# A change to a kernel

A Trainium2 kernel in Tile. Each change is traced through the code before it is run; then its result is given, and at the end why.

## The inputs

From the reference program:

~~~python
D_MODEL = 1024
BATCH = 1
SEQ = 1024
DEPTH = 1
N_META = 16
BLOCK = 128
ATTN_WIDTH = D_MODEL // 2
ATTN_HEADS = 8
ATTN_HEAD_DIM = ATTN_WIDTH // ATTN_HEADS
LRU_WIDTH = D_MODEL // 2
LRU_HEADS = 8
LRU_HEAD_DIM = LRU_WIDTH // LRU_HEADS
CONV_WIDTH = 4
LRU_C = 8.0
MIX_WIDTH = ATTN_WIDTH + LRU_WIDTH
IN_COLS = 3 * ATTN_WIDTH + 2 * LRU_WIDTH
PEER_HEADS = 8
PEER_KEY_DIM = 256
PEER_HALF = PEER_KEY_DIM // 2
N_KEYS = 128
N_EXPERTS = N_KEYS * N_KEYS
PEER_TOPK = 16
DEEPNORM_ALPHA = (2.0 * DEPTH) ** 0.25
DEEPNORM_BETA = (8.0 * DEPTH) ** -0.25
NORM_EPS = 1e-5
kernel_name = "hymba_sb_rglru_peer_deepnorm"
_first_inputs = setup_inputs
_narrow_inputs = setup_inputs
~~~

The reference program's inputs, by name, type and shape:

~~~text
x: float32 [1, 1024, 1024]
meta_tokens: float32 [16, 1024]
ln_emb_g: float32 [1024]
ln_emb_b: float32 [1024]
w_in: float32 [1, 1024, 2560]
conv_w: float32 [1, 4, 512]
conv_b: float32 [1, 512]
gate_a_w: float32 [1, 8, 64, 64]
gate_a_b: float32 [1, 512]
gate_x_w: float32 [1, 8, 64, 64]
gate_x_b: float32 [1, 512]
lru_lambda: float32 [1, 512]
attn_norm_g: float32 [1, 512]
lru_norm_g: float32 [1, 512]
w_out: float32 [1, 1024, 1024]
ln1_g: float32 [1, 1024]
ln1_b: float32 [1, 1024]
peer_query_w: float32 [1, 1024, 8, 256]
peer_sub_keys: float32 [1, 8, 2, 128, 128]
peer_down: float32 [1, 16384, 1024]
peer_up: float32 [1, 16384, 1024]
ln2_g: float32 [1, 1024]
ln2_b: float32 [1, 1024]
~~~

## The kernel

This version passes the check below. Parts that the changes do not touch are left out, as marked.

~~~python
from contextlib import ExitStack
import concourse.bass as bass
import concourse.tile as tile
from concourse import mybir
from concourse._compat import with_exitstack
from concourse.masks import make_identity
F32 = mybir.dt.float32
F32R = mybir.dt.float32r
BF16 = mybir.dt.bfloat16
I32 = mybir.dt.int32
U32 = mybir.dt.uint32
AF = mybir.ActivationFunctionType
ALU = mybir.AluOpType
AX = mybir.AxisListType
PSUM = bass.MemoryType.PSUM
DRAM = bass.MemoryType.DRAM
P = 128
NM = 16
S = 1024
T = NM + S
D = 1024
KC = D // P
NT = S // P
NB = NT + 1
AW = 512
H = 8
TOPK = 16
NSLOT = H * TOPK
NKEYS = 128
EPS = 1e-5
ALPHA = 2.0 ** 0.25
NEG = -1e30
LOWEST = -3.4e38
ST = 2
HY = 1
DT = NT - ST
DF = DT - HY
ND = DT * P
NF = DF * P
NS = ST * P
GB = 32
NGB = ND // GB
GI = 4
GLB = 2
GC = 4
LNB = ((0, 3), (3, 6), (6, 9))
PF = 5
HPF = 5
HDW = 3
OHX = 2
TXB = 2
RW = 1
GEB = 1
SP0 = 0.05
SPF = 0.95
ACT_G = 5
POOL_G = 2
AE = ACT_G + POOL_G
NCH = NKEYS
TCH = ((0, 272), (272, 656), (656, T))
XE = 2
RAQ = {i: 1 + (i > 7) for i in range(1, 16)}
RAG = (2, 2, 2, 2, 3, 3)
RAM = {7: 2}
RA = sum(RAM.values()) + sum(RAQ.values()) + sum(RAG)
RAS = sorted([1 + 4 * i for i in range(min(RA, 32))] + [2 + 4 * i for i in range(RA - 32)])
@with_exitstack
def layer_kernel(ctx, tc, x, meta, vecs, chan, lnc, w_in, gate_w, w_out, wq, skT, down, downT, up, out, dbg=None):
    nc = tc.nc
    V, A, G, PE = nc.vector, nc.scalar, nc.gpsimd, nc.tensor
    SY = nc.sync
    dram = ctx.enter_context(tc.tile_pool(name="dram", bufs=1, space=DRAM))
    small = ctx.enter_context(tc.tile_pool(name="small", bufs=2))
    constx = ExitStack()
    const = constx.enter_context(tc.tile_pool(name="const", bufs=1, side="right"))
    ah_d = dram.tile([S, D], F32, name="ah_d")
    xh_d = dram.tile([S, D], F32, name="xh_d")
    al_d = dram.tile([KC, P, S], F32, name="al_d")
    ge_d = dram.tile([RA, P, NF], F32, name="ge_d")
    qx_d = dram.tile([16, P, NS], F32, name="qx_d")
    Gd = dram.tile([NGB, NCH // GI, P, GI * GB], F32, name="Gd")
    ones = const.tile([P, 1], F32, name="ones")
    G.memset(ones, 1.0)
    ch = const.tile([P, 4, 10], F32, name="ch")
    SY.dma_start(ch, chan)
    lc = const.tile([P, 4, KC], F32, name="lc")
    SY.dma_start(lc, lnc)
    rrl = const.tile([P, NT], F32, name="rrl")
    ident = const.tile([P, P], F32, name="ident")
    make_identity(nc, ident)
    def transpose(o, i):
        n = i.shape[0]
        PE.transpose(o, i, ident[:n, :n])
    def pin(i):
        tc.keep_in_program_order(i)
    class Pinned:
        def __getattr__(self, name):
            return lambda *a, **k: pin(getattr(V, name)(*a, **k))
    W = Pinned()
    def load_vec(pool, i, name):
        t = pool.tile([P, D], F32, name=name, tag=name)
        SY.dma_start(t, vecs[i].partition_broadcast(P))
        return t
    def split(hi, lo, src):
        A.activation(hi, src, AF.Copy)
        V.tensor_tensor(lo, src, hi.bitcast(F32), op=ALU.subtract)
    def mm3(o, lh, ll, rh, rl, start, stop, **kw):
        PE.matmul(o, ll, rh, start=start, stop=False, **kw)
        PE.matmul(o, lh, rh, start=False, stop=False, **kw)
        PE.matmul(o, lh, rl, start=False, stop=stop, **kw)
    def rsqrt_small(y, v, n, w, tag, small=small):
        s = small.tile([P, w], F32, name=tag + "s", tag=tag + "s")
        t = small.tile([P, w], F32, name=tag + "t", tag=tag + "t")
        A.activation(s[:n], v, AF.Sqrt)
        V.reciprocal(y, s[:n])
        V.tensor_tensor(t[:n], y, y, op=ALU.mult)
        V.tensor_tensor(t[:n], t[:n], v, op=ALU.mult)
        V.tensor_scalar(t[:n], t[:n], -0.5, 1.5, op0=ALU.mult, op1=ALU.add)
        V.tensor_tensor(y, y, t[:n], op=ALU.mult)
    def layer_norm(o, xt, n, g, b, beng, parts=1, done=None):
        st = small.tile([P, 2, 6], F32, name="lnst", tag="lnst")
        mv = small.tile([P, 2], F32, name="lnmv", tag="lnmv")
        ve = small.tile([P, 1], F32, name="lnve", tag="lnve")
        rs = small.tile([P, 1], F32, name="lnrs", tag="lnrs")
        nm = small.tile([P, 1], F32, name="lnnm", tag="lnnm")
        for i in range(2):
            V.bn_stats(st[:n, i, :], xt[:n, i * 512:(i + 1) * 512])
        V.bn_aggr(mv[:n], st[:n])
        V.tensor_scalar(ve[:n], mv[:n, 1:2], EPS, None, op0=ALU.add)
        rsqrt_small(rs[:n], ve[:n], n, 1, "lnr")
        V.scalar_tensor_tensor(nm[:n], mv[:n, 0:1], -1.0, rs[:n], op0=ALU.mult, op1=ALU.mult)
        for i in range(parts):
            cs = slice(i * D // parts, (i + 1) * D // parts)
            A.activation(o[:n, cs], xt[:n, cs], AF.Identity, bias=nm[:n], scale=rs[:n])
            if g is None:
                continue
            V.tensor_tensor(o[:n, cs], o[:n, cs], g[:n, cs], op=ALU.mult)
            beng.tensor_tensor(o[:n, cs], o[:n, cs], b[:n, cs], op=ALU.add)
            if done:
                done(cs)
    def transpose_split(hT, c0, src, n, pool, wk):
        for g4 in range(2):
            pt = pool.tile([P, 4, P], F32, name="tr")
            for c in range(4):
                cc = g4 * 4 + c
                transpose(pt[:, c, :n], src[:n, cc * P:(cc + 1) * P])
            tm = wk.tile([P, 4, P], F32, name="tm")
            for c in range(4):
                cc = g4 * 4 + c
                A.activation(tm[:, c, :n], pt[:, c, :n], AF.Identity, bias=lc[:, 3, cc:cc + 1], scale=lc[:, 2, cc:cc + 1])
            cs = slice(g4 * 4, g4 * 4 + 4)
            split(hT[0][:, cs, c0:c0 + n], hT[1][:, cs, c0:c0 + n], tm[:, :, :n])
    mixc = ExitStack()
    mpx = ExitStack()
    with ExitStack() as c1:
        hctx = ExitStack()
        hp = hctx.enter_context(tc.tile_pool(name="hp", bufs=1, side="right", reuse_waits="tile"))
        ap = c1.enter_context(tc.tile_pool(name="ap", bufs=1, reuse_waits="tile"))
        hT = [hp.tile([P, KC, T], F32R, name=f"hT{i}") for i in range(2)]
        wp = hctx.enter_context(tc.tile_pool(name="wp", bufs=2, side="right", reuse_waits="tile"))
        raws, slabs = {}, {}
        XR, GR = 3 * AW, 3 * AW + 512
# ... lines 163 to 166 left out
        def load_w(col):
            while col not in raws:
                c = raw_order.pop(0)
                raws[c] = wp.tile([P, KC, P], F32, name="wraw")
                SY.dma_start(raws[c], w_in[:, :, c:c + P])
            return raws.pop(col)
        def prep_slab():
            if slab_order:
                col = slab_order.pop(0)
                raw = load_w(col)
                wh = wp.tile([P, KC, P], F32R, name="wh")
                wl = wp.tile([P, KC, P], F32R, name="wl")
                split(wh, wl, raw)
                slabs[col] = (wh, wl)
        pps = c1.enter_context(tc.tile_pool(name="pps", bufs=2, space=PSUM, reuse_waits="tile"))
        xpx = ExitStack()
        xp = xpx.enter_context(tc.tile_pool(name="xp", bufs=2, side="right", reuse_waits="tile"))
        pre = set([XR] + slab_order[:-1])
        def pieces(col, use):
            if col in pre:
                prep_slab()
            wh, wl = slabs.pop(col)
            for a, b in TCH:
                ps = pps.tile([P, 512], F32, name="pp")
                for c in range(KC):
                    mm3(ps[:, :b - a], wh[:, c], wl[:, c], hT[0][:, c, a:b], hT[1][:, c, a:b], c == 0, c == KC - 1)
                use(a, b, ps[:, :b - a])
                yield
        def project(col, use):
            for _ in pieces(col, use):
                pass
        def conv_in(i):
            xr = xp.tile([P, 3 + T], F32, name="xr")
            G.memset(xr[:, :3], 0.0)
            return xr, pieces(XR + i * P, lambda a, b, ps: A.activation(xr[:, 3 + a:3 + b], ps, AF.Copy))
        with ExitStack() as c2:
            ga = c2.enter_context(tc.tile_pool(name="ga", bufs=1, reuse_waits="tile"))
            lw = c2.enter_context(tc.tile_pool(name="lw", bufs=3, reuse_waits="tile"))
            tps = c2.enter_context(tc.tile_pool(name="tps", bufs=4, space=PSUM, reuse_waits="tile"))
            mv9 = ga.tile([P, NT + 1, 2], F32, name="mv9")
            ve9 = ga.tile([P, NT + 1], F32, name="ve9")
            rs9 = ga.tile([P, NT + 1], F32, name="rs9")
            nm9 = ga.tile([P, NT + 1], F32, name="nm9")
            V.memset(mv9, 1.0)
            xts = []
            for j in range(NT + 1):
                n = NM if j == 0 else P
                xt = lw.tile([P, D], F32, name="xt", bufs=NT + 1)
                SY.dma_start(xt[:n], meta if j == 0 else x[(j - 1) * P:j * P, :])
                xts.append(xt)
            prep_slab()
            convs = {i: conv_in(i) for i in range(XE)}
            for bi, (j0, j1) in enumerate(LNB):
                for j in range(j0, j1):
                    n = NM if j == 0 else P
                    st = small.tile([P, 2, 6], F32, name="lnst", tag="lnst")
                    for i in range(2):
                        V.bn_stats(st[:n, i, :], xts[j][:n, i * 512:(i + 1) * 512])
                    V.bn_aggr(mv9[:n, j], st[:n])
                js = slice(j0, j1)
                V.tensor_scalar(ve9[:, js], mv9[:, js, 1], EPS, None, op0=ALU.add)
                rsqrt_small(rs9[:, js], ve9[:, js], P, j1 - j0, f"ln{bi}", ga)
                V.scalar_tensor_tensor(nm9[:, js], mv9[:, js, 0], -1.0, rs9[:, js], op0=ALU.mult, op1=ALU.mult)
                for j in range(j0, j1):
                    n = NM if j == 0 else P
                    A.activation(xts[j][:n], xts[j][:n], AF.Identity, bias=nm9[:n, j:j + 1], scale=rs9[:n, j:j + 1])
                    if j > 0:
                        G.dma_start(xh_d[(j - 1) * P:j * P, :], xts[j])
                c0 = 0 if j0 == 0 else NM + (j0 - 1) * P
                w = NM + (j1 - 1) * P - c0
                for c in range(KC):
                    pt = tps.tile([P, 512], F32, name="tr")
                    o = 0
                    for j in range(j0, j1):
                        n = NM if j == 0 else P
                        transpose(pt[:, o:o + n], xts[j][:n, c * P:(c + 1) * P])
                        o += n
                    tm = lw.tile([P, 3 * P], F32, name="tm")
                    A.activation(tm[:, :w], pt[:, :w], AF.Identity, bias=lc[:, 1, c:c + 1], scale=lc[:, 0, c:c + 1])
                    hi, lo = hT[0][:, c, c0:c0 + w], hT[1][:, c, c0:c0 + w]
                    if c % 2:
                        V.tensor_copy(hi, tm[:, :w])
                    else:
                        A.activation(hi, tm[:, :w], AF.Copy)
                    V.tensor_tensor(lo, tm[:, :w], hi.bitcast(F32), op=ALU.subtract)
                for xr, gen in convs.values():
                    next(gen)
        with ExitStack() as c2:
            vt = ap.tile([P, NB, AW], F32, name="vt")
            with ExitStack() as c3:
                lr = c3.enter_context(tc.tile_pool(name="lr", bufs=1, reuse_waits="tile"))
                l2 = c3.enter_context(tc.tile_pool(name="l2", bufs=2, reuse_waits="tile"))
                gps = c3.enter_context(tc.tile_pool(name="gps", bufs=3, space=PSUM, reuse_waits="tile"))
                mps = c3.enter_context(tc.tile_pool(name="mps", bufs=1, space=PSUM, reuse_waits="tile"))
                sp8 = lr.tile([P, 4], F32, name="sp8")
                nsp8 = lr.tile([P, 4], F32, name="nsp8")
                t0 = lr.tile([P, 4], F32, name="t0")
                t1 = lr.tile([P, 4], F32, name="t1")
                t2 = lr.tile([P, 4], F32, name="t2")
                t3 = lr.tile([P, 4], F32, name="t3")
                lam = ch[:, :, 7]
                def softplus():
                    A.activation(t0, lam, AF.Abs)
                    A.activation(t0, t0, AF.Exp, scale=-1.0)
                    V.tensor_scalar(t1, t0, 2.0, None, op0=ALU.add)
                    V.reciprocal(t1, t1)
                    V.tensor_tensor(t1, t0, t1, op=ALU.mult)
                    V.tensor_tensor(t2, t1, t1, op=ALU.mult)
                    V.memset(t3, 1.0 / 19.0)
                    for kk in (17, 15, 13, 11, 9, 7, 5, 3, 1):
                        V.tensor_tensor(t3, t3, t2, op=ALU.mult)
                        V.tensor_scalar(t3, t3, 1.0 / kk, None, op0=ALU.add)
                    V.tensor_tensor(t3, t3, t1, op=ALU.mult)
                    V.tensor_scalar(t0, lam, -1.0, 0.0, op0=ALU.mult, op1=ALU.max)
                    V.scalar_tensor_tensor(sp8, t3, 2.0, t0, op0=ALU.mult, op1=ALU.add)
                    V.tensor_scalar(sp8, sp8, 8.0, None, op0=ALU.mult)
                    V.tensor_scalar(nsp8, sp8, -1.0, None, op0=ALU.mult)
                ys = [lr.tile([P, T], F32, name=f"y{i}") for i in range(4)]
                rs_ = [lr.tile([P, T], F32, name=f"r{i}") for i in range(4)]
                ts_ = [lr.tile([P, T], F32, name=f"t_{i}") for i in range(4)]
                def lru_in(i):
                    y = ys[i]
                    xr, gen = convs.pop(i) if i in convs else conv_in(i)
                    for _ in gen:
                        pass
                    V.tensor_scalar(y, xr[:, 3:], ch[:, i, 3:4], ch[:, i, 4:5], op0=ALU.mult, op1=ALU.add)
                    for kk in range(3):
                        V.scalar_tensor_tensor(y, xr[:, kk:kk + T], ch[:, i, kk:kk + 1], y, op0=ALU.mult, op1=ALU.add)
                def lru_gates(i):
                    y = ys[i]
                    ig = l2.tile([P, T], F32, name="ig")
                    for gi, gt in ((0, rs_[i]), (1, ig)):
                        gw = l2.tile([P, P], F32, name=f"gw{gi}")
# ... lines 300 to 302 left out
                        for a, b in TCH:
                            ps = gps.tile([P, 512], F32, name="gp")
# ... lines 305 to 308 left out
                def values_w(half):
                    vh = [lr.tile([P, KC, 256], F32R, name=f"v{m}") for m in range(2)]
                    for c4 in range(2):
                        raw = load_w(2 * AW + half * 256 + c4 * P)
                        cs = slice(c4 * P, c4 * P + P)
                        split(vh[0][:, :, cs], vh[1][:, :, cs], raw)
                    return vh
                def values(half, vh):
                    for b in range(NB):
                        t0 = 0 if b == 0 else NM + (b - 1) * P
                        ps = pps.tile([P, 512], F32, name="pp")
                        for c in range(KC):
                            mm3(ps[:, :256], hT[0][:, c, t0:t0 + P], hT[1][:, c, t0:t0 + P], vh[0][:, c], vh[1][:, c], c == 0, c == KC - 1)
                        m = NM if b == 0 else P
                        A.activation(vt[:m, b, half * 256:half * 256 + 256], ps[:m, :256], AF.Copy)
                lru_in(0)
# ... lines 325 to 338 left out
                for i in range(4):
                    sq = l2.tile([P, T], F32, name="ig")
# ... lines 341 to 345 left out
                ms = mps.tile([P, NT], F32, name="ms")
                ggs = []
                def lru_sum(i):
                    for j in range(NT):
                        PE.matmul(ms[:, j:j + 1], ggs[i][:, j * P:(j + 1) * P], ones,
                                  start=(i == 0 and j == 0), stop=(i == 3), skip_group_check=True)
                for i in range(4):
                    gg = l2.tile([P, T], F32, name="gg", bufs=2)
# ... lines 354 to 362 left out
                mv = small.tile([P, NT], F32, name="msv")
# ... lines 364 to 366 left out
            kp = c2.enter_context(tc.tile_pool(name="kp", bufs=2, reuse_waits="tile"))
            wk = c2.enter_context(tc.tile_pool(name="awk", bufs=2, reuse_waits="tile"))
            zps = c2.enter_context(tc.tile_pool(name="zps", bufs=2, space=PSUM, reuse_waits="tile"))
            trps = c2.enter_context(tc.tile_pool(name="trps0", bufs=2, space=PSUM, reuse_waits="tile"))
            pops = c2.enter_context(tc.tile_pool(name="pops", bufs=2, space=PSUM, reuse_waits="tile"))
            evn = [0]
            wch = {}
            identb = kp.tile([P, P], BF16, name="identb", bufs=1)
            V.tensor_copy(identb, ident)
            mask = kp.tile([P, P], BF16, name="mask", bufs=1)
            G.memset(mask, 0.0)
            G.affine_select(out=mask, in_=mask, compare_op=ALU.is_gt, fill=NEG, base=0, pattern=[[-1, P]], channel_multiplier=1)
            def load_wo(c, wr, mp):
                raw = wr.tile([P, D], F32, name="raw")
                SY.dma_start(raw, w_out[c * P:(c + 1) * P, :])
                wh = mp.tile([P, D], F32R, name=f"woh{c}")
                wl = mp.tile([P, D], F32R, name=f"wol{c}")
                gcol = ch[:, c % 4, 8 + c // 4:9 + c // 4]
                A.activation(wh, raw, AF.Copy, scale=gcol)
                V.scalar_tensor_tensor(wl, raw, gcol, wh.bitcast(F32), op0=ALU.mult, op1=ALU.subtract)
                wch[c] = (wh, wl)
            def att_a(u):
# ... lines 389 to 394 left out
                for e in range(2):
                    rows = slice(64 * e, 64 * e + 64)
                    be = wk.tile([P, T], F32, name=f"be{e}")
                    om = wk.tile([P, T + 1], F32, name="om")
                    for a in range(0, ns, step):
                        b = min(ns, a + step)
                        z = zps.tile([P, 512], F32, name="z")
# ... lines 402 to 414 left out
            def att_b(u, bes):
                p, j, KS, kl, QS = u
                nb = j + 2
                po = pops.tile([P, P], F32, name="po")
                aTs = []
                for e in range(2):
                    be = bes[e]
                    aT = wk.tile([P, NB, P], F32, name=f"aT{e}")
                    for b0 in range(0, nb, 4):
                        f = min(nb - b0, 4)
                        pt = trps.tile([P, 4, P], F32, name="tr")
# ... lines 426 to 442 left out
                ao = wk.tile([P, P], F32, name="ao")
                A.activation(ao, po, AF.Copy)
                A.dma_start(al_d[p][:, j * P:(j + 1) * P], ao)
            def pair(p, res):
                kh = kp.tile([P, T], F32R, name="kh", bufs=1)
                kl = kp.tile([P, T], F32R, name="kl")
                qh = kp.tile([P, S], F32R, name="qh", bufs=1)
                ql = kp.tile([P, S], F32R, name="ql", bufs=1)
                KS = [kp.tile([P, T], F32R, name=f"KS{e}") for e in range(2)]
                QS = [kp.tile([P, S], F32R, name=f"QS{e}") for e in range(2)]
# ... lines 453 to 456 left out
                def use(a, b, ps):
                    a2 = max(a, NM)
                    A.activation(qh[:, a2 - NM:b - NM], ps[:, a2 - a:], AF.Copy, scale=0.125)
                    V.scalar_tensor_tensor(ql[:, a2 - NM:b - NM], ps[:, a2 - a:], 0.125, qh[:, a2 - NM:b - NM].bitcast(F32), op0=ALU.mult, op1=ALU.subtract)
                yield from pieces(p * P, use)
                for e in range(2):
                    r, o = slice(64 * e, 64 * e + 64), slice(64 - 64 * e, 128 - 64 * e)
                    G.dma_start(QS[e][r], qh[r])
                    G.dma_start(QS[e][o], ql[r])
                res.append((KS, kl, QS))
            def mixed(c, j, sq=None):
                ml = wr.tile([P, 4, P], F32R, name="ml")
                mh = wo.tile([P, 4, P], F32R, name="mh")
                al = ml.bitcast(F32)
                SY.dma_start(al, al_d[c:c + 4, :, j * P:(j + 1) * P].rearrange("c p t -> p c t"))
                if sq is not None:
                    A.activation(sq, al, AF.Square)
                split(mh, ml, al)
                return mh, ml
            def lru_mix(j):
                mh, ml = mixed(4, j)
                hr = wr.tile([P, D], F32, name="raw")
# ... lines 479 to 481 left out
                for hf in range(2):
                    cs = slice(hf * 512, hf * 512 + 512)
                    ps = pps.tile([P, 512], F32, name="pp")
                    for c in range(4):
                        wh, wl = wch[4 + c]
                        mm3(ps, mh[:, c], ml[:, c], wh[:, cs], wl[:, cs], c == 0, c == 3)
                    V.scalar_tensor_tensor(hr[:, cs], ps, rrl[:, j:j + 1], hr[:, cs], op0=ALU.mult, op1=ALU.add)
                SY.dma_start(ah_d[j * P:(j + 1) * P, :], hr)
            prev = None
            res = []
            for _ in pair(0, res):
                pass
            for p in range(4):
                cur = res.pop()
                gen = pair(p + 1, res) if p < 3 else iter(())
                for j in range(NT):
                    u = (p, j, *cur)
                    bes = att_a(u)
                    if prev is not None:
                        att_b(*prev)
                    prev = (u, bes)
                    next(gen, None)
                    if p == 2 and j == 6:
                        hctx.close()
                        wr = mixc.enter_context(tc.tile_pool(name="wr", bufs=2, side="right", reuse_waits="tile"))
                        wo = mixc.enter_context(tc.tile_pool(name="wo", bufs=2, side="right", reuse_waits="tile"))
                        mp = mixc.enter_context(tc.tile_pool(name="mp", bufs=1, side="right", reuse_waits="tile"))
                        mpa = mpx.enter_context(tc.tile_pool(name="mpa", bufs=1, side="right", reuse_waits="tile"))
# ... lines 510 to 513 left out
                    if p == 2 and j >= 6:
                        for c in (4, 5) if j == 6 else (6, 7):
                            load_wo(c, wr, mpa)
                    if p == 3:
# ... lines 518 to 521 left out
    main = ctx.enter_context(tc.tile_pool(name="main", bufs=1, reuse_waits="tile"))
    acc = main.tile([P, DT, D], F32, name="acc")
    h1s = main.tile([P, ST, D], F32, name="h1s")
    idx = main.tile([P, ST, NSLOT], I32, name="idx")
    gws = main.tile([P, ST, NSLOT], F32, name="gws")
    hTd = [main.tile([P, KC, NF], F32R, name=f"hTd{i}") for i in range(2)]
    h1 = [acc[:, i] for i in range(DT)] + [h1s[:, i] for i in range(ST)]
    def mix_out(h1, hTd, hTs):
        with mixc as c1:
            wm = c1.enter_context(tc.tile_pool(name="wm", bufs=2, side="right", reuse_waits="tile"))
            zps = c1.enter_context(tc.tile_pool(name="zps", bufs=3, space=PSUM, reuse_waits="tile"))
            trps = c1.enter_context(tc.tile_pool(name="trps", bufs=2, space=PSUM, reuse_waits="tile"))
            sps = c1.enter_context(tc.tile_pool(name="sps", bufs=1, space=PSUM, reuse_waits="tile"))
            def prep(j):
                sq = wm.tile([P, 4, P], F32, name="sq", bufs=1)
                mh, ml = mixed(0, j, sq)
                SY.dma_start(h1[j], ah_d[j * P:(j + 1) * P, :])
                mv = wm.tile([P, 1], F32, name="mva")
                rra = wm.tile([P, 1], F32, name="rra")
                ss = sps.tile([P, 1], F32, name="ss")
                for c in range(4):
                    PE.matmul(ss, sq[:, c], ones, start=(c == 0), stop=(c == 3))
                V.tensor_scalar(mv, ss, 1.0 / AW, EPS, op0=ALU.mult, op1=ALU.add)
                rsqrt_small(rra, mv, P, 1, "ra", wm)
                return mh, ml, rra
            def body(j, mh, ml, rra):
                for hf in range(2):
                    cs = slice(hf * 512, hf * 512 + 512)
                    ps = zps.tile([P, 512], F32, name="z")
                    for c in range(4):
                        wh, wl = wch[c]
                        mm3(ps, mh[:, c], ml[:, c], wh[:, cs], wl[:, cs], c == 0, c == 3)
                    V.scalar_tensor_tensor(h1[j][:, cs], ps, rra, h1[j][:, cs], op0=ALU.mult, op1=ALU.add)
                layer_norm(h1[j], h1[j], P, None, None, None)
            def tail(j):
                hT, jj = (hTd, j) if j < DF else (hTs, j - DF)
                transpose_split(hT, jj * P, h1[j], P, trps, wm)
                G.tensor_tensor(h1[j], h1[j], g1, op=ALU.mult)
                G.tensor_tensor(h1[j], h1[j], b1, op=ALU.add)
            nxt = prep(0)
            g1 = load_vec(mp, 2, "eg")
# ... lines 563 to 573 left out
    def topk_pools(c1, n, wb, side):
        tk = c1.enter_context(tc.tile_pool(name=f"tk{n}", bufs=1, side=side, reuse_waits="tile"))
        tkw = c1.enter_context(tc.tile_pool(name=f"tkw{n}", bufs=wb, side=side, reuse_waits="tile"))
        iotb = tk.tile([P, n, TOPK, TOPK], BF16, name=f"iotb{n}")
        G.iota(iotb, pattern=[[0, n], [1, TOPK], [0, TOPK]], base=0, channel_multiplier=0, allow_small_or_imprecise_dtypes=True)
        return tk, tkw, iotb
    def topk_scores(tkw, sps, sk, qsrc, n, sbb):
        sbs = []
        for j0 in range(0, n, 4):
            js = range(j0, min(n, j0 + 4))
            sc = sps.tile([P, 4, P], F32, name="sc")
            for j in js:
                PE.matmul(sc[:, j - j0], qsrc[:, j * P:(j + 1) * P], sk, start=True, stop=True)
            sb = tkw.tile([P, min(n, 4), P], F32, name="sb", bufs=sbb)
            A.activation(sb[:, :len(js)], sc[:, :len(js)], AF.Copy)
            sbs.append(sb)
        return sbs
    def topk1(W, tkw, sbs, n, v16, i16, between=None):
        for j in range(n):
            if between:
                between()
            s1 = sbs[j // 4][:, j % 4]
            s2 = tkw.tile([P, P], F32, name="s2")
            W.max(out=v16[:, j, 0:8], in_=s1)
            W.max_index(out=i16[:, j, 0:8], in_max=v16[:, j, 0:8], in_values=s1)
            W.match_replace(out=s2, in_to_replace=v16[:, j, 0:8], in_values=s1, imm_value=LOWEST)
            W.max(out=v16[:, j, 8:16], in_=s2)
            W.max_index(out=i16[:, j, 8:16], in_max=v16[:, j, 8:16], in_values=s2)
    def topk_cand(tkw, n, vv):
        cand = tkw.tile([P, n, 80], F32, name="cand", bufs=1)
        v1, v2 = vv[:, 0], vv[:, 1]
        G.tensor_tensor(cand[:, :, 0:16], v2, v1[:, :, 0:1].broadcast_to([P, n, 16]), op=ALU.add)
        G.tensor_tensor(cand[:, :, 16:72].rearrange("p n (a b) -> p n a b", b=8),
                        v1[:, :, 1:8].unsqueeze(3).broadcast_to([P, n, 7, 8]),
                        v2[:, :, 0:8].unsqueeze(2).broadcast_to([P, n, 7, 8]), op=ALU.add)
        G.tensor_tensor(cand[:, :, 72:80], v1[:, :, 8:16], v2[:, :, 0:1].broadcast_to([P, n, 8]), op=ALU.add)
        return cand
    def topk_pos(W, tkw, n, cand, tv):
        pos = tkw.tile([P, n, TOPK], U32, name="pos")
        for j in range(n):
            cf = cand[:, j]
            c2 = tkw.tile([P, 80], F32, name="c2")
# ... lines 616 to 620 left out
        rc = tkw.tile([P, 2, n, TOPK], U32, name="rc")
        W.tensor_scalar(rc[:, 0], pos, 3, None, op0=ALU.logical_shift_right)
        W.tensor_scalar(rc[:, 1], pos, 7, None, op0=ALU.bitwise_and)
        rf = tkw.tile([P, 2, n, TOPK], F32, name="rf")
        W.tensor_copy(rf, rc)
        ec = tkw.tile([P, n, TOPK], F32, name="ec")
        a0 = tkw.tile([P, n, TOPK], F32, name="a0")
        ab = tkw.tile([P, 2, n, TOPK], BF16, name="ab")
# ... lines 629 to 635 left out
    def topk_look(W, tkw, iotb, n, ab, ii, selo, G, ohb):
        ib = tkw.tile([P, 2, n, TOPK], BF16, name="ib")
        W.tensor_copy(ib, ii)
        for half in range(2):
            oh = tkw.tile([P, n, TOPK, TOPK], BF16, name="oh", bufs=ohb)
            W.tensor_tensor(oh, ab[:, half].unsqueeze(2).broadcast_to([P, n, TOPK, TOPK]), iotb[:, :n], op=ALU.is_equal)
            G.tensor_tensor(oh, oh, ib[:, half].unsqueeze(3).broadcast_to([P, n, TOPK, TOPK]), op=ALU.mult)
            G.tensor_tensor(oh[:, :, 0:8], oh[:, :, 0:8], oh[:, :, 8:16], op=ALU.add)
            G.tensor_tensor(oh[:, :, 0:4], oh[:, :, 0:4], oh[:, :, 4:8], op=ALU.add)
            G.tensor_tensor(oh[:, :, 0:2], oh[:, :, 0:2], oh[:, :, 2:4], op=ALU.add)
            G.tensor_tensor(selo[half], oh[:, :, 0], oh[:, :, 1], op=ALU.add)
    def queries(hTd, hTs, zps, sps, pool, tkw, iotb, tv, sel):
        pieces = [(hTd, 0, NF // 2, 0), (hTd, NF // 2, NF, 0), (hTs, 0, S - NF, NF)]
        back = [None]
        def second(h, vv, ii):
            cand = topk_cand(tkw, DT, vv)
            yield
            ab = topk_pos(V, tkw, DT, cand, tv[:, h])
            yield
            hs = slice(h * TOPK, (h + 1) * TOPK)
            topk_look(V, tkw, iotb, DT, ab, ii, [sel[:, half, :, hs] for half in range(2)], V if h == H - 1 else G, 2)
            yield
        def step():
            if back[0] is not None:
                next(back[0])
        slab = [load_slab(wq[:, :, :P])]
        for h in range(H):
            vv = tkw.tile([P, 2, DT, TOPK], F32, name="vv")
            ii = tkw.tile([P, 2, DT, TOPK], U32, name="ii")
            sk = pool.tile([P, 2, P], F32, name="sk")
# ... lines 666 to 669 left out
            for half in range(2):
                hh = 2 * h + half
                wh, wl = slab.pop()
                qt = pool.tile([P, S], F32, name="qt")
                for hT, a, b, o in pieces:
                    ps = zps.tile([P, 512], F32, name="z")
# ... lines 676 to 697 left out
    def softmax(n, tv, gw, tkw):
        te = tkw.tile([P, H, n, TOPK], F32, name=f"te{n}", tag="te", bufs=1)
        sm = tkw.tile([P, H, n], F32, name=f"sm{n}", tag="sm", bufs=1)
        V.tensor_tensor(te, tv, tv[:, :, :, 0:1].broadcast_to([P, H, n, TOPK]), op=ALU.subtract)
        A.activation(te, te, AF.Exp)
        V.tensor_reduce(sm, te, axis=AX.X, op=ALU.add)
        V.reciprocal(sm, sm)
        V.tensor_tensor(gw.rearrange("p n (h k) -> p h n k", h=H), te, sm.unsqueeze(3).broadcast_to([P, H, n, TOPK]), op=ALU.mult)
    tr = ctx.enter_context(tc.tile_pool(name="trw", bufs=2, reuse_waits="tile"))
    dn = ctx.enter_context(tc.tile_pool(name="dn", bufs=2, reuse_waits="tile"))
    pA = ExitStack()
    dps1 = pA.enter_context(tc.tile_pool(name="dps1", bufs=1, space=PSUM, reuse_waits="tile"))
    ddn = {}
    HN = NF // 2
    def load_slab(src):
        raw = tr.tile([P, KC, P], F32, name="raw")
        SY.dma_start(raw, src)
        hi = dn.tile([P, KC, P], F32R, name="dh")
        lo = dn.tile([P, KC, P], F32R, name="dl")
        split(hi, lo, raw)
        return hi, lo
    def load_down(c):
        if c < NCH:
            ddn[c] = load_slab(downT[c])
    def down_gelu(c, dps, ge):
        hi, lo = ddn.pop(c)
        pss = [dps.tile([P, 512], F32, name=f"dps{i}") for i in range(2)]
        rs = [slice(i * HN, (i + 1) * HN) for i in range(2)]
        for k in range(KC):
            for i in range(2):
                PE.matmul(pss[i][:, :HN], lo[:, k], hTd[0][:, k, rs[i]], start=(k == 0), stop=False)
            for i in range(2):
                PE.matmul(pss[i][:, :HN], hi[:, k], hTd[0][:, k, rs[i]], start=False, stop=False)
                PE.matmul(pss[i][:, :HN], hi[:, k], hTd[1][:, k, rs[i]], start=False, stop=(k == KC - 1))
        for i in range(2):
            A.activation(ge[:, rs[i]], pss[i][:, :HN], AF.Gelu_apprx_tanh)
    ra = iter(range(RA))
    def run_ahead():
        c = next(ra)
        load_down(RAS[c])
        ge = geps[0].tile([P, NF], F32, name="ge")
        down_gelu(RAS[c], dps1, ge)
        SY.dma_start(ge_d[c], ge)
    mpx.close()
    selctx = ExitStack()
    selp = selctx.enter_context(tc.tile_pool(name="selp", bufs=1, reuse_waits="tile"))
    selI = selp.tile([P, 2, DT, NSLOT], BF16, name="selI")
    gwd = selp.tile([P, DT, NSLOT], F32, name="gwd")
    idh = selp.tile([P, NSLOT], I32, name="idh")
    ach = selp.tile([P, NSLOT], F32, name="ach")
    geps = [selctx.enter_context(tc.tile_pool(name="gep", bufs=GEB, reuse_waits="tile"))]
    hxc = ExitStack()
    hx = hxc.enter_context(tc.tile_pool(name="hx", bufs=1, reuse_waits="tile"))
    hTs = [hx.tile([P, KC, S - NF], F32R, name=f"hTs{i}") for i in range(2)]
    mix_out(h1, hTd, hTs)
    rps = []
    if HY:
        rpx = ExitStack()
        rps.append(rpx.enter_context(tc.tile_pool(name="rp", bufs=HPF, side="right", reuse_waits="tile")))
    uu, ww, gg = {}, {}, {}
    def gather(src, ix):
        row = rps[-1].tile([P, D], F32, name="row")
        G.indirect_dma_start(out=row, out_offset=None, in_=src, in_offset=bass.IndirectOffsetOnAxis(ap=ix, axis=0))
        return row
    def dot(row, h, o):
        W.tensor_tensor_reduce(out=row, in0=row, in1=h, scale=1.0, scalar=0.0, op0=ALU.mult, op1=ALU.add, accum_out=o)
    hq, hrows = [], []
    def hyb_ready(h):
        hs = slice(h * TOPK, (h + 1) * TOPK)
        W.scalar_tensor_tensor(idh[:, hs], selI[:, 0, DF, hs], float(NKEYS), selI[:, 1, DF, hs], op0=ALU.mult, op1=ALU.add)
        hq.extend(range(h * TOPK, (h + 1) * TOPK))
    def hyb_fill():
        while hq and len(hrows) < HPF - 1:
            t = hq.pop(0)
            hrows.append((t, gather(down, idh[:, t:t + 1])))
    def hyb(n):
        for _ in range(n):
            if not (hq or hrows):
                return
            hyb_fill()
            t, row = hrows.pop(0)
            hyb_fill()
            dot(row, acc[:, DF], ach[:, t:t + 1])
            if t == NSLOT - 1:
                A.activation(ach, ach, AF.Gelu_apprx_tanh)
                V.tensor_tensor(gwd[:, DF], gwd[:, DF], ach, op=ALU.mult)
    zps = pA.enter_context(tc.tile_pool(name="zps2", bufs=3, space=PSUM, reuse_waits="tile"))
    trps = pA.enter_context(tc.tile_pool(name="trps2", bufs=1, space=PSUM, reuse_waits="tile"))
    sps = pA.enter_context(tc.tile_pool(name="sps2", bufs=2, space=PSUM, reuse_waits="tile"))
    with ExitStack() as c1:
        tk, tkw, iotb = topk_pools(c1, DT, 2, "left")
        tv = tk.tile([P, H, DT, TOPK], F32, name="tv")
        qp = c1.enter_context(tc.tile_pool(name="qp", bufs=2, reuse_waits="tile"))
# ... lines 791 to 795 left out
    with ExitStack() as c1:
        gb = c1.enter_context(tc.tile_pool(name="gb", bufs=2, reuse_waits="tile"))
        gt = c1.enter_context(tc.tile_pool(name="gt", bufs=2, reuse_waits="tile"))
        gc = c1.enter_context(tc.tile_pool(name="gc", bufs=1, reuse_waits="tile"))
        iof = gc.tile([P, NKEYS], F32, name="iof")
        G.iota(iof, pattern=[[1, NKEYS]], base=0, channel_multiplier=0, allow_small_or_imprecise_dtypes=True)
        iob = gc.tile([P, NKEYS, AE], BF16, name="iob")
        G.iota(iob, pattern=[[1, NKEYS], [0, AE]], base=0, channel_multiplier=0, allow_small_or_imprecise_dtypes=True)
        for j in range(DT):
            if j == DF:
                hyb(NSLOT)
            sf = gb.tile([P, 2, NSLOT], F32, name="sf")
            V.tensor_copy(sf, selI[:, :, j])
            pt = trps.tile([P, 3, P], F32, name="tr")
            for i, src in enumerate((sf[:, 0], sf[:, 1], gwd[:, j])):
                transpose(pt[:, i], src)
            sT = gb.tile([P, 3, P], F32, name="sT")
            A.activation(sT, pt, AF.Copy)
            sTb = gb.tile([P, P], BF16, name="sTb")
            V.tensor_copy(sTb, sT[:, 0])
            for t0 in range(0, P, GB):
                st = gb.tile([P, NKEYS, GB], F32, name="gst")
                for t8 in range(t0, t0 + GB, 8):
                    bt = gt.tile([P, 8, P], F32, name="bt")
                    at = gt.tile([P, 8, P], F32, name="at_")
                    V.tensor_tensor(bt, iof.unsqueeze(1).broadcast_to([P, 8, P]),
                                    sT[:, 1, t8:t8 + 8].unsqueeze(2).broadcast_to([P, 8, P]), op=ALU.is_equal)
                    ae = gt.tile([P, NKEYS, AE], BF16, name="ae")
# ... lines 824 to 830 left out
                    if POOL_G:
                        qs = slice(ACT_G, AE)
                        G.tensor_tensor(at[:, qs], ae[:, :, qs].rearrange("p n q -> p q n"),
                                        sT[:, 2, t8 + ACT_G:t8 + AE].unsqueeze(2).broadcast_to([P, POOL_G, NKEYS]), op=ALU.mult)
                    for q4 in range(2):
                        gpt = zps.tile([P, 4, P], F32, name="z")
                        for q in range(4):
                            PE.matmul(gpt[:, q], bt[:, q4 * 4 + q], at[:, q4 * 4 + q], start=True, stop=True)
                        tt0 = t8 - t0 + q4 * 4
                        A.activation(st[:, :, tt0:tt0 + 4].rearrange("p i t -> p t i"), gpt, AF.Copy)
                    if t8 // 8 % HDW == 0:
                        hyb(1)
                blk = (j * P + t0) // GB
                SY.dma_start(Gd[blk].rearrange("g p f -> p g f"), st.rearrange("p (g i) t -> p g (i t)", i=GI))
            for c in range(RAG[j]):
                run_ahead()
    pA.close()
    if HY:
        rpx.close()
    selctx.close()
    constx.close()
    with ExitStack() as c1:
        upp = c1.enter_context(tc.tile_pool(name="upp", bufs=GC, side="right", reuse_waits="tile"))
        gex = c1.enter_context(tc.tile_pool(name="gex", bufs=1, side="right", reuse_waits="tile"))
        glp = c1.enter_context(tc.tile_pool(name="glp", bufs=GLB, side="right", reuse_waits="tile"))
        wpp = c1.enter_context(tc.tile_pool(name="wpp", bufs=GC + 1, reuse_waits="tile"))
        dps = c1.enter_context(tc.tile_pool(name="dps", bufs=2, space=PSUM, reuse_waits="tile"))
        ups = c1.enter_context(tc.tile_pool(name="ups", bufs=3, space=PSUM, reuse_waits="tile"))
        scps = c1.enter_context(tc.tile_pool(name="scps", bufs=1, space=PSUM))
        cxk = ExitStack()
        tkx, tkxw, iotx = topk_pools(cxk, ST, TXB, "left")
        tvx = tkx.tile([P, H, ST, TOPK], F32, name="tvx")
        selx = tkx.tile([P, 2, ST, NSLOT], BF16, name="selx")
        def topk_x(h):
            vv = tkxw.tile([P, 2, ST, TOPK], F32, name="vv")
            ii = tkxw.tile([P, 2, ST, TOPK], U32, name="ii")
            sbs = []
            for half in range(2):
                sk = tkxw.tile([P, P], F32, name="sk")
                SY.dma_start(sk, skT[:, 2 * h + half])
                qx = tkxw.tile([P, NS], F32, name="qx")
                SY.dma_start(qx, qx_d[2 * h + half])
                sbs.append(topk_scores(tkxw, scps, sk, qx, ST, 1))
                yield
            for half in range(2):
                topk1(W, tkxw, sbs[half], ST, vv[:, half], ii[:, half])
                yield
            cand = topk_cand(tkxw, ST, vv)
            yield
            ab = topk_pos(W, tkxw, ST, cand, tvx[:, h])
            yield
            hs = slice(h * TOPK, (h + 1) * TOPK)
            topk_look(W, tkxw, iotx, ST, ab, ii, [selx[:, half, :, hs] for half in range(2)], G, OHX)
            yield
        def index_x(h):
            hs = slice(h * TOPK, (h + 1) * TOPK)
            W.scalar_tensor_tensor(idx[:, :, hs], selx[:, 0, :, hs], float(NKEYS), selx[:, 1, :, hs], op0=ALU.mult, op1=ALU.add)
        def sparse_units():
            for h in range(H):
                for i, _ in enumerate(topk_x(h)):
                    if h > 0 and i == 2:
                        index_x(h - 1)
                    yield
            index_x(H - 1)
            softmax(ST, tvx, gws, tkxw)
            cxk.close()
            rps.append(c1.enter_context(tc.tile_pool(name="rp", bufs=PF, reuse_waits="tile")))
            sp = c1.enter_context(tc.tile_pool(name="sp", bufs=1, reuse_waits="tile"))
            units = [(j, s, k) for j in range(ST) for k in range(2) for s in range(NSLOT)]
            rows = {}
            def fetch(u):
                if u < len(units):
                    j, s, k = units[u]
                    rows[u] = gather((down, up)[k], idx[:, j, s:s + 1])
            for u in range(PF - 1):
                fetch(u)
            for u, (j, s, k) in enumerate(units):
                fetch(u + PF - 1)
                row = rows.pop(u)
                if k == 0:
                    if s == 0:
                        act = sp.tile([P, NSLOT], F32, name="act")
                    dot(row, h1s[:, j], act[:, s:s + 1])
                    if s == NSLOT - 1:
                        A.activation(act, act, AF.Gelu_apprx_tanh)
                        V.tensor_tensor(gws[:, j], act, gws[:, j], op=ALU.mult)
                        V.tensor_scalar(h1s[:, j], h1s[:, j], ALPHA, None, op0=ALU.mult)
                else:
                    pin(V.scalar_tensor_tensor(h1s[:, j], row, gws[:, j, s:s + 1], h1s[:, j], op0=ALU.mult, op1=ALU.add))
                yield
        gen = sparse_units()
        nunits = 2 * ST * NSLOT + H * 7
        work = (NCH - RA) * KC * 3 * NF + (NCH - RA + RA * RW) * 2 * DT * 3 * 512
        state = dict(done=0, t=0)
        def sparse_to(n):
            while state["done"] < min(nunits, n):
                next(gen, None)
                state["done"] += 1
        def tick(d):
            state["t"] += d
            sparse_to(int(nunits * (state["t"] / work - SP0) / (SPF - SP0)))
        def load_up(c):
            raw = tr.tile([P, D], F32, name="raw")
            SY.dma_start(raw, up[c * P:(c + 1) * P, :])
            hi = upp.tile([P, D], F32R, name="uh")
            lo = upp.tile([P, D], F32R, name="ul")
            split(hi, lo, raw)
            uu[c] = (hi, lo)
        def load_g(g, q):
            if g * GI < NCH:
                if q == 0:
                    gg[g] = glp.tile([P, NGB, GI, GB], F32, name="gl")
                bs = slice(q * NGB // GI, (q + 1) * NGB // GI)
                SY.dma_start(gg[g][:, bs].rearrange("p b i t -> p b (i t)"), Gd[bs, g].rearrange("b p f -> p b f"))
        def down_chunk(c):
# ... lines 946 to 949 left out
            wh = wpp.tile([P, ND], F32R, name="wh")
            wl = wpp.tile([P, ND], F32R, name="wl")
            ge = gex.tile([P, NF], F32, name="gex")
            if c in RAS:
                SY.dma_start(ge, ge_d[RAS.index(c)])
            else:
                down_gelu(c, dps, ge)
                if rest:
# ... lines 958 to 962 left out
        def final(j):
            o = rps[-1].tile([P, D], F32, name="row")
            layer_norm(o, h1[j], P, g2, b2, G if j < DT - 2 else V, 1 if j < DT - 1 else 2,
                       lambda cs: SY.dma_start(out[j * P:(j + 1) * P, cs], o[:, cs]))
        rest = [c for c in range(NCH) if c not in RAS]
        for _ in range(2):
            load_down(rest.pop(0))
        down_chunk(0)
        for c0 in range(0, NCH, GC):
            cs = range(c0, c0 + GC)
            for c in cs:
                load_up(c)
                if c + 1 < NCH:
# ... lines 976 to 978 left out
            if c0 == NCH - GC:
                sparse_to(nunits)
                g2 = load_vec(tr, 4, "raw")
                b2 = load_vec(tr, 5, "raw")
                for j in range(DT, NT):
                    final(j)
            for u in range(2 * DT):
                j, hf = u // 2, u % 2
                hsl = slice(hf * 512, hf * 512 + 512)
                ps = ups.tile([P, 512], F32, name="ups")
                for c in cs:
                    mm3(ps, ww[c][0][:, j * P:(j + 1) * P], ww[c][1][:, j * P:(j + 1) * P], uu[c][0][:, hsl], uu[c][1][:, hsl], c == c0, c == c0 + GC - 1)
                if c0 == 0:
                    V.scalar_tensor_tensor(acc[:, j, hsl], acc[:, j, hsl], ALPHA, ps, op0=ALU.mult, op1=ALU.add)
                else:
                    V.tensor_tensor(acc[:, j, hsl], acc[:, j, hsl], ps, op=ALU.add)
                if c0 == NCH - GC and hf == 1:
                    final(j)
                tick(sum(RW if c in RAS else 1 for c in cs) * 3 * 512)
            for c in cs:
                ww.pop(c)
                uu.pop(c)
def _layout(inputs):
    import numpy as np
    f = {k: np.ascontiguousarray(v) for k, v in inputs.items()}
    c4 = lambda a: a.reshape(4, P).T
    chan = np.stack([c4(f["conv_w"][0, i]) for i in range(4)]
                    + [c4(f["conv_b"][0]), c4(f["gate_a_b"][0]), c4(f["gate_x_b"][0]), c4(f["lru_lambda"][0]),
                       c4(f["attn_norm_g"][0]), c4(f["lru_norm_g"][0])], axis=2)
    pk = lambda w: w.reshape(KC, P, -1).transpose(1, 0, 2)
    d = dict(
        x=f["x"][0],
# ... lines 1011 to 1025 left out
def kernel(**inputs):
    import concourse.bacc as bacc
    from concourse.bass_utils import run_bass_kernel_spmd
    arrays = _layout(inputs)
    nc = bacc.Bacc("TRN2", target_bir_lowering=False, num_devices=1)
    args = [nc.dram_tensor(k, v.shape, mybir.dt.from_np(v.dtype), kind="ExternalInput").ap() for k, v in arrays.items()]
    out = nc.dram_tensor("out", (S, D), F32, kind="ExternalOutput").ap()
    with tile.TileContext(nc) as tc:
        layer_kernel(tc, *args, out)
    r = run_bass_kernel_spmd(nc, [arrays], core_ids=[0])
    return r.results[0]["out"].reshape(1, S, D)
~~~

## The check

Each version is built for the chip and then run in the instruction-level simulator with its race detector on. The run must end, and the outputs must be finite and agree with the reference within bounds. A version can fail by a data race, a semaphore race, a deadlock, NaN or inf, wrong values, a read of memory that it has not written, or a refusal by the build. The simulator fills memory that was never written with NaN and refuses most reads of bytes that still belong to an earlier tile. Tile gives a tile its slot at its first write; tiles of one tag take their slots in the order in which the code first writes them, while other ready work may be reordered; a deadlock over slots is found when the kernel is built. The race detector takes semaphore waits and drains, with what follows from them, as order. Queue order serves between TensorE's matmuls and transposes, except in the row-tile case below; on another engine it does not order a compute instruction's write after an earlier compute instruction's read, whatever the distance. It also counts as data races, when nothing orders them, two engines on one PSUM bank and 32-partition quadrant, reads included; two matmuls from different row tiles of one tiling mode into one bank and quadrant; and two Pool instructions in which different Q7 cores both read or both write the same 16 partitions, the cores being counted from each operand's start partition. A wait on an engine's compute instruction covers its earlier compute instructions. Most reads of SBUF or PSUM bytes last written under another tensor's name are refused, padding included.

## Change 1, to the kernel above

~~~diff
--- before.py
+++ after.py
@@ -31,8 +31,8 @@
 ALPHA = 2.0 ** 0.25
 NEG = -1e30
 LOWEST = -3.4e38
-ST = 2
-HY = 1
+ST = 3
+HY = 0
 DT = NT - ST
 DF = DT - HY
 ND = DT * P
~~~

### Trace

1. The diff has one hunk with two constants. `ST = 2` becomes 3, which feeds DT, ND, NS, NGB, h1s, idx, gws, qx_d, Gd, the sparse top-k tiles and `units`. `HY = 1` becomes 0, which feeds DF, the `if HY:` pool `rp` on the right, and the hybrid path through `hq`. The diff writes no semaphore or pool tag by hand.

2. The derived values are DT = 8-3 = 5 (was 6), DF = 5-0 = 5 (was 5), ND = 640 (was 768), NF = 640 (same), NS = 384 (was 256) and NGB = 20 (was 24). HN stays 320, so `pss[i][:, :HN]` is 1280 bytes, inside a 2 KiB bank.

3. Does the tile split still cover eight token tiles? `h1` lists acc 0..4 and h1s 0..2, eight entries. `tail(j)` sends j = 0..4 to hTd and j = 5, 6, 7 to hTs at columns 0, 128, 256. hTs is `S - NF` = 384 wide, exactly filled. In `queries`, pieces are (0,320), (320,640) and 384 columns at offset 640, each under 512. This closes.

4. With HY = 0, `rps` is empty until `sparse_units` appends its pool. Could `gather` index an empty list earlier? `hyb(1)` meets `if not (hq or hrows): return`; `if j == DF: hyb(NSLOT)` never fires, since j stops at 4. Only `hyb_ready` fills hq, and it would index selI at DF = 5 in a tile of five. Its calls sit in left-out lines; whether they test HY cannot be seen, and nothing is concluded from them.

5. Space in the last phase. The main pool changes by acc -4096, h1s +4096, idx +512, gws +512: +1024 bytes. wpp shrinks by 5 x 2 x 512 = 5120, glp by 2 x 2048 = 4096. The ST-sized top-k tiles grow by about half: iotx, tvx and selx 1536 together, the double-buffered qx 1024 and oh 1024, te 512, sb 512, cand 320, the rest under 2 KiB. Growth stays below the 9216 bytes saved. In the query phase selI and gwd shrink by 512 each, offsetting main's growth, and DT-sized top-k tiles shrink. No new shortage shows.

6. G blocks: `blk = (j * P + t0) // GB` runs 0 to (512+96)/32 = 19, filling NGB = 20. `load_g` reads q x 20 // 4, that is 0-5, 5-10, 10-15, 15-20. Complete.

7. Sparse generator: `nunits` = 2 x 3 x 128 + 56 = 824. `topk_x` yields seven times a head, so 56 plus 768 yields match. `topk_scores` with n = 3 makes one sb of three columns, inside one bank of sc. `final` runs j = 5..7 after `sparse_to(nunits)`. Consistent.

8. Run-ahead is where a literal depends on DT: `RAG = (2, 2, 2, 2, 3, 3)` has six entries. RAQ sums to 7 + 16 = 23, RAM to 2, RAG to 14, so RA = 39. ge_d has 39 rows and RAS 39 chunks. The consumer is `for c in range(RAG[j])` within `for j in range(DT)`. Previously j = 0..5 gave 14 calls; now j = 0..4 gives 2+2+2+2+3 = 11. Nothing recomputes RA.

9. Do the unseen callers make up the three? `c = next(ra)` hands out rows in order and only 39 exist. The passing version needed all 39 rows and could not exceed them, so the callers in mix_out and queries supply 25, as RAM and RAQ say. The printed schedule names no further caller. The total is 36: rows 0..35 written by `SY.dma_start(ge_d[c], ge)`, rows 36, 37, 38 by nobody.

10. Are those rows read? RAS holds 1, 5, ..., 125 and 2, 6, ..., 26; the top three entries, indices 36..38, are 117, 121, 125. `rest` excludes them, so `down_chunk(c)` takes `if c in RAS: SY.dma_start(ge, ge_d[RAS.index(c)])`. At c = 117 this loads ge_d[36], a DRAM row no instruction wrote. That follows on every schedule; the rest of down_chunk is partly omitted, but the load is printed.

11. Weighing: space, shapes and the sparse counts hold on the printed lines; the HY guard in queries stays unseen. The certain fault is the read of unwritten ge_d rows 36 to 38. The memory holds NaN, so NaN in `ge` would be the consequence if the load itself were let through. The unwritten read comes first, so the forecast is a failure by reading memory never written.

Verdict before the run: it reads memory that it has not written, or goes out of bounds (chance of passing: 4 in 100).

### Result

The version produced NaN or inf.

~~~text
NonfiniteError: ge_d_66 has 81920 nan elements, 100%
~~~

## Trying a fix

Steps 8 to 10 found it: RAG promises 14 calls, DT = 5 makes 11. The message's 81920 elements are P * NF = 128 * 640, one whole unwritten row of ge_d. Five entries summing to 14 keep RA, RAS and the consumers unchanged.

~~~diff
--- before.py
+++ after.py
@@ -61,5 +61,5 @@
 XE = 2
 RAQ = {i: 1 + (i > 7) for i in range(1, 16)}
-RAG = (2, 2, 2, 2, 3, 3)
+RAG = (2, 3, 3, 3, 3)
 RAM = {7: 2}
 RA = sum(RAM.values()) + sum(RAQ.values()) + sum(RAG)
~~~

Five entries sum to 14, so RA stays 39 and the j loop now makes the three missing calls; rows 36 to 38 are written before the last phase loads them. No pool or tile changes size, and three calls per j already occurred in the passing version. The remaining risk is a fault hidden behind the NaN, in the sparse path with ST = 3 or in left-out lines of queries and down_chunk; the build and the traced counts make that small. Chance of passing: 90 in 100.

The patched version passed the check.

The pass confirms that a five-entry `RAG` summing to 14 cures the fault with `ST = 3` and `HY = 0` kept; the patched version was not run on a chip. It gives up no part of the change and writes no wait by hand: three calls now follow j = 1 to 3 as well. `RAG` remains a literal beside a computed `DT`, so an assertion that `len(RAG) == DT` is still worth adding.

## Why change 1 failed

The rule is in the code: a row of `ge_d` that is loaded must first have been stored by `run_ahead`. `RA` sums the whole of `RAG`, while `for j in range(DT)` uses only its first `DT` entries. Before the change `DT` was 6, the length of `RAG`, so both counts agreed. A chip would be harmed too: by the code, those loads would fetch whatever HBM held in place of the Gelu results for three chunks (not run).

The trace in hindsight. The forecast was right that the version fails and from which rows, but not about the kind of failure: the run reported NaN or inf, where the verdict named a read of unwritten memory. Step 8 decided it, recounting `RAG` against `range(DT)`; steps 9 and 10 carried the shortfall of three to the unwritten rows. Step 11 is wrong only in the kind of failure that it forecast: the check reported the unwritten data of `ge_d` as NaN, not as a read of unwritten memory.

Step 9 inferred its 25 earlier calls from `RAM` and `RAQ`, since the call sites in `mix_out` and `queries` are left out. The patched version bears the number out: with 14 calls in the loop, fewer than 25 before it would leave a loaded row unwritten, and more would exhaust `ra`. Step 4's doubt over `hyb_ready` rests on left-out lines. The patched version passed with `HY = 0`, so those lines bring no failure of the check there, though how they avoid it is still unseen.

To carry over. When a constant that sets a loop's trip count changes, recount every literal schedule that the loop indexes, and check that every row later loaded is still stored first.
